# A change to a kernel

A Trainium2 kernel in Tile. Each change is traced through the code before it is run; then its result is given, and at the end why.

## The inputs

From the reference program:

~~~python
D_MODEL = 1024
BATCH = 1
SEQ = 512
DEPTH = 1
HEAD_DIM = 64
D_ATTN = D_MODEL // 2
D_RWKV = D_MODEL - D_ATTN
N_Q_HEADS = D_ATTN // HEAD_DIM
N_KV_HEADS = max(1, N_Q_HEADS // 4)
Q_PER_KV = N_Q_HEADS // N_KV_HEADS
D_KV = N_KV_HEADS * HEAD_DIM
WINDOW = 128
BLOCK = 128
N_BUCKETS = 32
MAX_DISTANCE = 128
N_RWKV_HEADS = D_RWKV // HEAD_DIM
LORA_DECAY = 64
LORA_ICLR = 64
LORA_GATE = 128
RWKV_COLS = 3 * D_RWKV + LORA_DECAY + LORA_ICLR + LORA_GATE
RWKV_SPLITS = (D_RWKV, 2 * D_RWKV, 3 * D_RWKV, 3 * D_RWKV + LORA_DECAY, 3 * D_RWKV + LORA_DECAY + LORA_ICLR)
D_IN = D_ATTN + 2 * D_KV + RWKV_COLS
D_FF = 4 * D_MODEL
CONV_WIDTH = 3
NORM_EPS = 1e-6
GN_EPS = 64e-5
NEG_INF = -1e30
DEPTH_2 = 2
ROT_DIM = HEAD_DIM // 4
ROPE_THETA = 500000.0
Q_BLOCK = 128
EPS = 1e-6
FOX_HEADS = D_MODEL // (2 * HEAD_DIM)
FOX_WIDTH = FOX_HEADS * HEAD_DIM
FOX_FGATE_BIAS = 3.0
DIFF_V_DIM = 2 * HEAD_DIM
DIFF_HEADS = D_MODEL // (2 * DIFF_V_DIM)
DSA_NOPE = HEAD_DIM - ROT_DIM
def setup_inputs(seed=0):
    out = dict(first_inputs(seed))
    for name, value in second_inputs(seed + 1).items():
        if name != "x":
            out[name + "_2"] = value
    return out
def setup_inputs(seed=0):
    import zlib
    import numpy as np
    out = dict(_drawn_inputs(seed))
    spreads = {}
    factors = {'norm_mix_post': 2.691,
     'norm_ffn_pre': 2.943,
     'norm_ffn_post': 3.988,
     'sinks': 4.297,
     'ln_x_g': 3.039,
     'attn_norm_2': 3.798,
     'ffn_norm_2': 4.288,
     'final_norm_2': 2.848,
     'ev_fgate_b_2': 5.496,
     'ev_lambda_q1_2': 3.653,
     'ev_lambda_k1_2': 2.684,
     'ev_subln_2': 7.25,
     'od_kv_norm_2': 8.0,
     'ffn_conv_b_2': 4.213}
    for name, (base, spread) in spreads.items():
        noise = np.random.default_rng([zlib.crc32(name.encode()), seed]).standard_normal(out[name].shape)
        drawn = base * np.exp(spread * noise) if base else spread * noise
        out[name] = __import__('jax').numpy.asarray(drawn.astype(out[name].dtype))
    for name, factor in factors.items():
        out[name] = (out[name] * factor).astype(out[name].dtype)
    return out
~~~

## The kernel

This version passes the check below. Parts that the changes do not touch are left out, as marked.

~~~python
import math
from contextlib import ExitStack, contextmanager
import numpy as np
import concourse.bass as bass
import concourse.tile as tile
from concourse import mybir
from concourse._compat import with_exitstack
F32 = mybir.dt.float32
F32R = mybir.dt.float32r
BF16 = mybir.dt.bfloat16
I32 = mybir.dt.int32
AF = mybir.ActivationFunctionType
OP = mybir.AluOpType
# ... lines 14 to 20 stand in the diff
NB = 4
HD = 64
NEG = -1e30
GONE = -3e38
KAPPA = math.exp(-0.5)
ROT = 16
INV_FREQ = np.array([1.0, 0.1939227432012558, 0.03760603070259094, 0.007292664609849453,
                     0.0014142135623842478, 0.00027424818836152554, 5.3182957344688475e-05,
                     1.0313385246263351e-05], np.float32)
TWO_PI_PARTS = (6.25, 0.033203125, -1.8e-05)
FFN1 = dict(nf=32, chunks=((0, 16), (16, 32)))
FFN2 = dict(nf=22, chunks=((0, 11), (11, 22)))
F1 = {"z": 4, "za": 2, "zu": 2, "u": 3, "gh": 16, "gl": 16, "acc": 8}
F2 = {"z": 4, "za": 2, "zu": 2, "u": 3, "gh": 13, "gl": 13, "acc": 8}
M2 = {"ot": 7, "cT": 4, "aq": 3, "ak": 3, "avt": 3, "p": 4, "pT": 3, "PT": 4, "on": 2, "pre": 2}
# ... lines 36 to 41 left out
def _pv_layout():
    at = 0
    for name, n in (("n_mix_pre", 8), ("n_mix_post", 8), ("n_ffn_pre", 8), ("n_ffn_post", 8), ("shift", 14),
# ... lines 45 to 47 left out
        PV[name] = at
        at += n
    return at
NPV = _pv_layout()
class K:
    def __init__(self, tc, ctx, dbg):
        self.tc, self.nc, self.dbg = tc, tc.nc, dbg or {}
        self.c = ctx.enter_context(tc.tile_pool(name="cst", bufs=1))
        self.xp = ctx.enter_context(tc.tile_pool(name="xp", bufs=1))
        self.w = ctx.enter_context(tc.tile_pool(name="w", bufs=1))
        self.ps = ctx.enter_context(tc.tile_pool(name="ps", bufs=1, space=PSUM))
        self.dr = ctx.enter_context(tc.tile_pool(name="dr", bufs=1, space=DRAM))
        self.n = self.nq = self.nt = self.ns = 0
        self.pairs = None
        self.held = False
        self.spread = False
    @contextmanager
    def phase(self, name, bufs):
        with self.tc.tile_pool(name=name, bufs=1) as self.t:
            self.bufs = bufs
            yield
    def slot(self, name, shape=(P, S), dt=F32, tag=None):
        self.n += 1
        tag = tag or name
        if tag in GLOBAL:
            return self.xp.tile(list(shape), dt, name=f"{name}_{self.n}", tag=tag, bufs=GLOBAL[tag])
        return self.t.tile(list(shape), dt, name=f"{name}_{self.n}", tag=tag, bufs=self.bufs.get(tag, 1))
    def small(self, name, n, dt=F32):
        self.n += 1
        return self.t.tile([P, n], dt, name=f"{name}_{self.n}", tag="s_" + name, bufs=self.bufs.get("s_" + name, 2))
# ... lines 78 to 83 stand in the diff
        return self.ps.tile([P, S], F32, name=f"{tag}_{self.n}", tag=tag, bufs=BANKS[tag])
    def psq(self):
        self.nq += 1
        return self.bank("b" if self.spread and not self.held and self.nq % 3 == 0 else "q")
# ... lines 88 to 95 stand in the diff
    def pstr(self, tag="tr"):
        if tag == "tr":
            self.nt += 1
            tag = "n" if self.held else "na"[self.nt % 2]
        return self.bank(tag)
    def pso(self):
        return self.bank("o")
    def const(self, name, ap, dt=F32):
        t = self.c.tile(list(ap.shape), ap.dtype, name=name)
        self.nc.sync.dma_start(t, ap)
        if dt != ap.dtype:
# ... lines 107 to 113 left out
    def split(self, x, name):
        nc = self.nc
        hi, lo = self.slot(name + "h", dt=F32R), self.slot(name + "l", dt=F32R)
        nc.scalar.activation(hi, x, AF.Copy)
        nc.vector.tensor_tensor(lo, x, hi.bitcast(F32), op=OP.subtract)
        return hi, lo
    def rsqrt(self, v, n):
        nc = self.nc
        i, y, h, t = self.small("ri", n, I32), self.small("ry", n), self.small("rh", n), self.small("rt", n)
# ... lines 123 to 130 left out
    def bcast_rows(self, y, ptag="tr"):
        q = self.pstr(ptag)
        for b in range(y.shape[1]):
            self.nc.tensor.transpose(q[:, b * P:(b + 1) * P], y[:, b:b + 1].to_broadcast([P, P]), self.ident)
# ... lines 135 to 157 left out
    def inv_rms(self, xs, eps, ptag="tr", chains=1, spare=None):
        ss = self.pstr(ptag)
        nb = xs[0].shape[1] // P
        self.sums(ss, 0, self.squares(xs, chains, spare))
# ... lines 162 to 164 left out
    def scale(self, x, t, gm, cols=(0, S)):
# ... lines 166 to 175 left out
    def rstd(self, xs, ptag="tr", chains=1, spare=None):
        return self.keep(self.inv_rms(xs, 1e-6, ptag, chains, spare))
    def keep(self, q):
        bc = self.slot("bc")
        self.nc.scalar.activation(bc, q, AF.Copy)
# ... lines 181 to 185 left out
    def denses(self, qs, ws, rhs, cols=(0, S), ks=None):
# ... lines 187 to 204 left out
    def ahead(self, st, rhs, n, banks=()):
        for q in [self.psq() for _ in range(n)] + [self.bank(b) for b in banks]:
            self.dense(q, st, rhs)
            st.ready.append(q)
    def to_rows(self, x, name, ptag="tr"):
        nc = self.nc
        q = self.pstr(ptag)
        for b in range(NB):
            nc.tensor.transpose(q[:, b * P:(b + 1) * P], x[:, b * P:(b + 1) * P], self.ident)
        o = self.slot(name)
        nc.scalar.activation(o, q, AF.Copy)
        return o
    def ffn(self, x, h, up, down, cw, nf, chunks, act, done, bc=None, parts=((0, S),), mid=None, before=None, after=None):
        nc = self.nc
        if bc is None:
            self.ahead(up, h, CFG["fa"])
            bc = self.rstd(x)
        acc = {}
        for ci, (f0, f1) in enumerate(chunks):
# ... lines 224 to 226 left out
            for f in range(f0, f1):
                z = []
                for part in range(2):
                    q = self.proj(up, h)
# ... lines 231 to 235 left out
                    nc.scalar.activation(y, v, AF.Identity, bias=col(3), scale=col(2))
                    nc.vector.scalar_tensor_tensor(y[:, 1:], v[:, :S - 1], col(1), y[:, 1:], op0=OP.mult, op1=OP.add)
                    nc.vector.scalar_tensor_tensor(y[:, 2:], v[:, :S - 2], col(0), y[:, 2:], op0=OP.mult, op1=OP.add)
# ... lines 239 to 257 left out
            for m in range(8):
                q = self.psq()
                self.dense(q, down, g)
                if ci == 0:
                    acc[m] = self.slot("acc")
                    nc.scalar.activation(acc[m], q, AF.Copy)
                else:
                    nc.vector.tensor_tensor(acc[m], acc[m], q, op=OP.add)
class Fill:
    def __init__(self, k):
        self.k, self.tasks, self.late, self.cur, self.left = k, [], [], None, 0
# ... lines 269 to 300 left out
    def step(self):
# ... lines 302 to 306 left out
        while True:
            if self.cur is None:
                if not self.tasks:
                    return False
                self.cur = self.tasks.pop(0)()
            try:
                next(self.cur)
                self.left -= 1
                return True
            except StopIteration:
                self.cur = None
# ... lines 318 to 338 left out
class Stream:
    def __init__(self, k, ap):
        self.pool = 0
        self.k, self.ap, self.i, self.cur, self.ready, self.raw, self.units = k, ap, 0, None, [], None, []
    def fetch(self):
        k = self.k
        k.n += 1
        raw = k.w.tile([P, 8, P], F32, name=f"raw_{k.n}", tag="raw", bufs=3)
        k.nc.sync.dma_start(raw, self.ap[self.i // 8 + len(self.units)])
        self.raw = raw
    def take(self):
        r = self.i % 8
        if r == 0:
            self.cur = self.units.pop(0) if self.units else self.unit()
        self.i += 1
        n = 8 // len(self.cur[0])
        return tuple(w[r // n][:, r % n] for w in self.cur)
# ... lines 356 to 358 left out
    def unit(self, tags=None):
# ... lines 360 to 362 left out
        raw, self.raw = self.raw, None
        if tags:
            hi, lo = ([k.slot("xw", (P, 4, P), F32R, tag=t) for t in ts] for ts in (tags[:2], tags[2:]))
        else:
            hi = [k.w.tile([P, 8, P], F32R, name=f"wh_{k.n}", tag="wh", bufs=2)]
            lo = [k.w.tile([P, 8, P], F32R, name=f"wl_{k.n}", tag="wl", bufs=2)]
        n = 8 // len(hi)
        for i, (a, b) in enumerate(zip(hi, lo)):
            part = raw[:, i * n:(i + 1) * n]
            nc.scalar.activation(a, part, AF.Copy)
# ... lines 373 to 375 left out
HALVES = ((0, S // 2), (S // 2, S))
EV_LEAD, EV_RATE, HURRY = 14, 4.6, 600
OD_RATE, OD_RATE2 = 5.5, 1.9
def post_add(k, x, y, g, eps, cols, h, g2, i):
    nc = k.nc
    bc = k.inv_rms(y, eps, chains=CFG["yc"][i])
    def apply():
        for m in range(8):
            yc, xc = y[m], x[m][:, cols[0]:cols[1]]
            nc.vector.scalar_tensor_tensor(yc, yc, k.pv[:, g + m:g + m + 1], bc, op0=OP.mult, op1=OP.mult)
            (nc.vector if CFG["xa"][i][m] == "V" else nc.gpsimd).tensor_tensor(xc, xc, yc, op=OP.add)
            k.scale(x[m], h[m], k.pv[:, g2 + m:g2 + m + 1], cols)
    return apply
def boundary(k, x, h, st, applies, banks, tags, post, more=None):
    ws = [[st.take() for _ in range(8)] for _ in banks]
    qs = [k.bank(b) for b in banks]
    heads = []
    for i, cols in enumerate(HALVES):
        c0, c1 = cols
        applies[i]()
        k.denses(qs, ws, h, cols)
        if more:
            more(cols)
        heads.append(k.squares([t[:, c0:c1] for t in x], CFG["xc"][i], tags[i]))
    st.ready += qs
    ss = k.pstr()
    for i in range(2):
        k.sums(ss, 2 * i, heads[i])
    bc = k.keep(k.inv_norm(ss, 4, D, 1e-6))
# ... lines 405 to 411 stand in the diff
    ps2 = ctx.enter_context(k.tc.tile_pool(name="ps2", bufs=1, space=PSUM))
    k.pairs = [ps2.tile([P, 2, S], F32, name=f"s{i}") for i in range(PAIRS)]
    for m in range(8):
        k.dump(f"x1_{m}", x[m])
    nc = k.nc
    k.c = ctx.enter_context(k.tc.tile_pool(name="cst2", bufs=1))
    with k.phase("f1", F1):
        y, applies, nxt, carry = [], [], [], []
        def done(m, q, acc, cols):
            nc.vector.tensor_tensor(acc, acc, q, op=OP.add)
            if cols == HALVES[0]:
# ... lines 423 to 428 left out
        def before(i):
            if i == 1:
                nxt.append(k.stream(I["ev_w_in"]))
                nxt[1].pool = CFG["ev"]
                nxt[1].prepare(CFG["xf"])
# ... lines 434 to 438 left out
        k.ffn(x, h, up, down, PV["cw1"], act=AF.Gelu_apprx_tanh, done=done, bc=bc, parts=HALVES, mid=mid, before=before, after=after, **FFN1)
        h, st = nxt
        q = k.pss()
        bc = boundary(k, x, h, st, applies, CFG["fb"], ("zu", "u"), CFG["fp"], lambda cols: gate_dense(k, q, carry[0], h, cols))
# ... lines 443 to 445 left out
def gate_weights(k, I):
# ... lines 447 to 451 left out
    nc.scalar.activation(wz[:, :, 0:8], wf, AF.Copy)
    nc.vector.tensor_tensor(wz[:, :, 8:16], wf, wz[:, :, 0:8].bitcast(F32), op=OP.subtract)
    return wz
def gate_dense(k, q, wz, h, cols):
    c0, c1 = cols
    for kk in range(8):
        for i in range(2):
            k.nc.tensor.matmul(q[:, c0:c1], wz[:, kk], h[kk][i][:, c0:c1], start=(kk == 0 and i == 0), stop=(kk == 7 and i == 1))
# ... lines 460 to 466 left out
def first_mixer(k, I):
# ... lines 468 to 474 left out
    hw0 = k.small("hw0", 4)
    nc.vector.tensor_scalar(hw0, pv[:, PV["w0"]:PV["w0"] + 4], 0.5, None, op0=OP.mult)
    ha0 = k.small("ha0", 4)
    nc.vector.tensor_scalar(ha0, pv[:, PV["a0"]:PV["a0"] + 4], 0.5, None, op0=OP.mult)
    hka = k.small("hka", 8)
    nc.vector.tensor_scalar(hka[:, 0:4], pv[:, PV["k_a"]:PV["k_a"] + 4], 0.5, None, op0=OP.mult)
    nc.vector.tensor_scalar(hka[:, 4:8], pv[:, PV["k_a"]:PV["k_a"] + 4], -0.5, None, op0=OP.mult)
    st = k.stream(I["w_in"])
    st.pool = CFG["wi"]
    st.fetch()
    x0 = load_x(k, I)
# ... lines 486 to 492 stand in the diff
    gup = k.slot("gup")
    nc.sync.dma_start(gup, I["w_gate_up"])
    blk1 = k.slot("blk1", (P, P + 2))
    nc.sync.dma_start(blk1, I["c_blk"])
    reset = k.slot("reset")
    nc.gpsimd.memset(reset, 1.0)
    nc.gpsimd.memset(reset.rearrange("p (c t) -> p c t", t=C)[:, :, 0:1], 0.0)
    tinit = k.slot("tinit", (P, 8, 32))
    nc.sync.dma_start(tinit, I["c_tinit"])
    msk = k.slot("msk", (P, 2, C))
    nc.sync.dma_start(msk, I["c_rw"])
    oT, SW = {}, {}
# ... lines 505 to 518 stand in the diff
        vec = k.slot("swp")
        nc.vector.tensor_tensor(vec[:8, :384], q[:8, :384], wm[:8, :384], op=OP.add)
        scr = k.dr.tile([8, 384], F32, name="relscr")
        nc.gpsimd.dma_start(scr, vec[:8, :384])
        J = k.slot("J", (P, P))
        nc.gpsimd.dma_start(J, I["c_rev"])
        sk = k.small("sink", 8)
        nc.gpsimd.dma_start(sk, I["sinks"].partition_broadcast(P))
        nsk = k.small("nsink", 8)
        nc.vector.tensor_scalar(nsk, sk, -1.0, None, op0=OP.mult)
        SW.update(sink=sk, nsink=nsk, J=J, scr=scr)
    def shifted(i, name):
        q = k.proj(st, h)
        u = k.slot("u")
        nc.vector.tensor_tensor(u, q, hbc, op=OP.mult)
        y = k.slot(name)
        nc.scalar.activation(y, u, AF.Identity, scale=om[:, i:i + 1])
        nc.vector.scalar_tensor_tensor(y[:, 1:], u[:, :S - 1], pcol("shift", i), y[:, 1:], op0=OP.mult, op1=OP.add)
# ... lines 537 to 544 left out
    def E(n, i=0):
        return dict(V=nc.vector, G=nc.gpsimd, A=nc.scalar)[CFG[n][i]]
    def chunks(t):
        return t.rearrange("p (c t) -> p c t", t=C)
    DP = {}
    def stage_d(j):
        DP[j] = shifted(j, "rkv"), shifted(4 + j, "rkv"), shifted(8 + j, "rkv")
    def stage_a(j):
        r, kt, v = DP[j]
        q = k.pss()
        nc.tensor.matmul(q, lora[0:64, j * P:(j + 1) * P], z[0:64], start=True, stop=True)
        ld = k.slot("ld")
        nc.scalar.activation(ld, q, AF.Tanh, bias=hw0[:, j:j + 1], scale=0.5)
        nc.vector.tensor_scalar(ld, ld, -0.5 * KAPPA, -0.5 * KAPPA, op0=OP.mult, op1=OP.add)
        cs = k.slot("cs")
        nc.vector.tensor_tensor_scan(cs, reset, ld, 0.0, op0=OP.mult, op1=OP.add)
        q = k.pss()
        nc.tensor.matmul(q, lora[64:128, j * P:(j + 1) * P], z[64:128], start=True, stop=True)
        th = k.slot("th")
        nc.scalar.activation(th, q, AF.Tanh, bias=ha0[:, j:j + 1], scale=0.5)
        dec, inv = k.slot("dec"), ld
        nc.scalar.activation(dec, cs, AF.Exp)
        nc.scalar.activation(inv, cs, AF.Exp, scale=-1.0)
        kk, sq = k.slot("kk"), k.slot("ksq")
        (nc.scalar.activation(kk, kt, AF.Copy, scale=pcol("k_k", j)) if CFG["kk"] == "A" else E("kk").tensor_scalar(kk, kt, pcol("k_k", j), None, op0=OP.mult))
        nc.scalar.activation(sq, kk, AF.Square)
        n2 = k.pss()
        for b in range(NB):
# ... lines 573 to 576 left out
        wide = k.slot("kti", (P, 8, 64))
        nc.vector.tensor_copy(wide, y[:, :, None].to_broadcast([P, 8, 64]))
        bc = k.pss()
        for b in range(NB):
            nc.tensor.transpose(bc[:, b * P:(b + 1) * P], wide[:, 2 * b:2 * b + 2].rearrange("p a b -> p (a b)"), k.ident)
        nc.vector.tensor_tensor(kk, kk, bc, op=OP.mult)
        kk3, dec3 = chunks(kk), chunks(dec)
        ar = k.slot("ar", (P, 8, 2, C))
        at3, rt = ar[:, :, 0], ar[:, :, 1]
        nc.vector.scalar_tensor_tensor(at3[:, :, 1:], kk3[:, :, 1:], -1.0, dec3[:, :, :C - 1], op0=OP.mult, op1=OP.mult)
        nc.vector.tensor_scalar(at3[:, :, 0:1], kk3[:, :, 0:1], -1.0, None, op0=OP.mult)
        E("rt").tensor_tensor(rt, chunks(r), dec3, op=OP.mult)
        t1 = k.slot("t1")
        (nc.scalar.activation(t1, th, AF.Identity, scale=hka[:, j:j + 1], bias=hka[:, 4 + j:5 + j]) if CFG["t1"] == "A" else E("t1").tensor_scalar(t1, th, hka[:, j:j + 1], hka[:, 4 + j:5 + j], op0=OP.mult, op1=OP.add))
        nc.vector.scalar_tensor_tensor(kt, t1, 1.0, kt, op0=OP.add, op1=OP.mult)
        E("th").tensor_scalar(th, th, 0.5, 0.5, op0=OP.mult, op1=OP.add)
        bt, kti = sq, k.slot("kti")
        E("bt").tensor_tensor(bt, kk, th, op=OP.mult)
        nc.vector.tensor_tensor(bt, bt, inv, op=OP.mult)
        nc.vector.tensor_tensor(kti, kt, inv, op=OP.mult)
        rk = t1
        nc.vector.scalar_tensor_tensor(rk, r, pcol("r_k", j), kt, op0=OP.mult, op1=OP.mult)
# ... lines 599 to 602 left out
        last = dec3[:, :, C - 1:C].to_broadcast([P, 8, C])
        bh, kh = th, kk
        E("bh").tensor_tensor(chunks(bh), chunks(bt), last, op=OP.mult)
        E("kh").tensor_tensor(chunks(kh), chunks(kti), last, op=OP.mult)
# ... lines 607 to 610 left out
        before, upto = msk[:, 0:1].to_broadcast([P, 2, C]), msk[:, None, 1:2].to_broadcast([P, 2, 2, C])
        for i in range(2):
            for hh in range(2):
                hs = slice(64 * hh, 64 * hh + 64)
                q = k.pss()
                for b2 in range(2):
                    for c in range(2):
# ... lines 618 to 621 left out
                        nc.tensor.matmul(q[cs_, 256 * b2:256 * b2 + 128], bt[hs, ts_], both, start=True, stop=True)
# ... lines 623 to 628 left out
        vt, bht, kht = k.to_rows(v, "vt", "s"), k.to_rows(bh, "bht", "s"), k.to_rows(kh, "kht", "s")
        X = [k.slot("x", (P, 4, 2, 64)) for _ in range(2)]
        q = k.pss()
        at = cs
        (nc.scalar.activation(chunks(at), at3, AF.Copy) if CFG["at"] == "A" else E("at").tensor_copy(chunks(at), at3))
        for b in range(NB):
            nc.tensor.transpose(q[:, b * P:(b + 1) * P], at[:, b * P:(b + 1) * P], k.ident)
        q2 = k.pss()
        for c in range(2):
            cs_ = slice(64 * c, 64 * c + 64)
            for u in range(8):
                nc.tensor.matmul(q2[cs_, u * 64:(u + 1) * 64], aak[cs_, u], vt[cs_, u * 64:(u + 1) * 64], start=True, stop=True)
        for i in range(2):
            nc.scalar.activation(X[i][:, :, 0], q[:, i * 256:(i + 1) * 256].rearrange("p (u d) -> p u d", d=64), AF.Copy)
            nc.scalar.activation(X[i][:, :, 1], q2[:, i * 256:(i + 1) * 256].rearrange("p (u d) -> p u d", d=64), AF.Copy)
        R[j] = dict(aab=aab, aq=aq, vt=vt, bht=bht, kht=kht, X=X, ar=ar, bon=bon, pc=pc)
    def inverse_rows(j):
        s2 = k.dr.tile([4, 32, 8, 32], F32, name=f"s2_{j}")
        M, T = k.slot("invm", (P, 32, 32)), k.slot("invt", (P, 8, 32))
        (nc.scalar.activation(T, tinit, AF.Copy) if CFG["ti"] == "A" else E("ti").tensor_copy(T, tinit))
        ab = R[j]["aab"]
        for o in (32, 96):
            nc.scalar.activation(ab[o:o + 32, :, 0:32], ab[o:o + 32, :, 32:64], AF.Copy)
        nc.vector.transpose(out=M, in_=ab[:, :, 0:32].rearrange("r u c -> r c u")[:, :, None, :].to_broadcast([P, 32, 4, 8]))
        tmp = k.slot("invp", (P, 256))
        for s in range(31):
            a, t = s // 4 + 1, 31 - s
            tv = tmp[:, :a * t].rearrange("p (a t) -> p a t", t=t)
            E("inv", j).tensor_tensor(tv, T[:, :a, s:s + 1].to_broadcast([P, a, t]),
                                    M[:, s + 1:, s:s + 1].rearrange("p t o -> p o t").to_broadcast([P, a, t]), op=OP.mult)
            E("inv", j).tensor_tensor(T[:, :a, s + 1:], T[:, :a, s + 1:], tv, op=OP.add)
        for g in range(4):
            nc.sync.dma_start(s2[g].rearrange("(i g) u c -> (g u) i c", g=4), T[32 * g:32 * g + 32])
        RT = k.slot("RT", (P, 8, P))
        nc.gpsimd.memset(RT, 0.0)
        for s4 in range(4):
            nc.sync.dma_start(RT[32 * s4:32 * s4 + 32, :, 32 * s4:32 * s4 + 32], s2[s4])
        R[j]["RT"] = RT
    def b_bank(j):
        return CFG["bb"][j]
    def o_bank(j):
        return CFG["ob"][j]
    def inverse_join(j):
        RT, ab = R[j]["RT"], R[j]["aab"]
# ... lines 673 to 676 left out
        q = k.pstr(b_bank(j))
# ... lines 678 to 683 left out
        for c in range(2):
            o = 64 * c + 32
            nc.scalar.activation(Q[o:o + 32], q[o:o + 32, :256].rearrange("p (u a) -> p u a", a=32), AF.Copy)
        q = k.pstr(b_bank(j))
# ... lines 688 to 693 left out
        for c in range(2):
            o = 64 * c
            nc.scalar.activation(RT[o:o + 32, :, o + 32:o + 64],
                                 q[o:o + 32, :256].rearrange("p (u a) -> p u a", a=32), AF.Copy)
    RW = {}
    F = [k.slot("F", (P, 4, P)) for _ in range(2)]
    for f in F:
        nc.gpsimd.memset(f, 0.0)
    def stage_b(j):
        r = R[j]
        aq, vt, bht, kht, ar = r["aq"], r["vt"], r["bht"], r["kht"], r["ar"]
        WU = r["X"]
        for i in range(2):
            q = k.pstr(b_bank(j))
            for u in range(4):
                nc.tensor.matmul(q[:, u * P:(u + 1) * P], r["RT"][:, 4 * i + u], WU[i][:, u].rearrange("p a d -> p (a d)"),
                                 start=True, stop=True)
            nc.scalar.activation(WU[i], q.rearrange("p (u a d) -> p u a d", a=2, d=64), AF.Copy)
        for c in range(2):
            cs_ = slice(64 * c, 64 * c + 64)
            q = k.pstr(b_bank(j))
            for hh in range(2):
                hs = slice(64 * hh, 64 * hh + 64)
                for b in range(NB):
# ... lines 718 to 724 left out
            for hh in range(2):
                hs = slice(64 * hh, 64 * hh + 64)
                for i in range(2):
                    nc.scalar.activation(F[i][hs, c:4:2, hs], q[hs, 256 + i * 128:384 + i * 128].rearrange("p (b d) -> p b d", d=64),
                                         AF.Copy)
        qo = k.pstr(o_bank(j))
        S0 = None
        for ch in range(8):
            b, c = divmod(ch, 2)
            cs_ = slice(64 * c, 64 * c + 64)
            if ch < 7:
                q = k.pstr(b_bank(j))
                if ch:
                    nc.tensor.matmul(q[:, :P], F[ch // 4][:, ch % 4], S0, start=True, stop=True)
                for hh in range(2):
                    u = 2 * b + hh
                    hs = slice(64 * hh, 64 * hh + 64)
                    nc.tensor.matmul(q[hs, hs], kht[cs_, u * 64:(u + 1) * 64], vt[cs_, u * 64:(u + 1) * 64],
                                     start=(ch == 0), stop=False, skip_group_check=True)
                    nc.tensor.matmul(q[hs, hs], bht[cs_, u * 64:(u + 1) * 64], WU[u // 4][cs_, u % 4, 1],
                                     start=False, stop=True, skip_group_check=True)
                S1 = k.slot("ST", (P, P))
                if ch == 0:
                    nc.gpsimd.memset(S1, 0.0)
                    for hh in range(2):
                        hs = slice(64 * hh, 64 * hh + 64)
                        nc.vector.tensor_copy(S1[hs, hs], q[hs, hs])
                else:
                    nc.vector.scalar_tensor_tensor(S1, S0, r["pc"][:, ch:ch + 1], q[:, :P], op0=OP.mult, op1=OP.add)
            if ch:
                nc.tensor.matmul(qo[cs_, b * P:(b + 1) * P], ar[:, ch, 1], S0, start=True, stop=True)
            for hh in range(2):
                u = 2 * b + hh
                o = qo[cs_, u * 64:(u + 1) * 64]
                nc.tensor.matmul(o, aq[u // 4][cs_, u % 4, 0], WU[u // 4][cs_, u % 4, 1], start=(ch == 0), stop=False,
                                 skip_group_check=True)
                nc.tensor.matmul(o, aq[u // 4][cs_, u % 4, 1], vt[cs_, u * 64:(u + 1) * 64], start=False,
                                 stop=True, skip_group_check=True)
            S0 = S1
# ... lines 764 to 767 left out
        xc, sq = k.slot("xc", (P, 8, 64)), k.slot("xq", (P, 8, 64))
        nc.vector.tensor_tensor(xc, q3, mu[:, :, None].to_broadcast([P, 8, 64]), op=OP.subtract)
        nc.scalar.activation(sq, xc, AF.Square)
# ... lines 771 to 774 left out
        nc.vector.tensor_tensor(xc, xc, y[:, :, None].to_broadcast([P, 8, 64]), op=OP.mult)
        q = k.pstr(b_bank(j))
        for b in range(NB):
            nc.tensor.transpose(q[:, b * P:(b + 1) * P], xc[:, 2 * b:2 * b + 2].rearrange("p a d -> p (a d)"), k.ident)
        t = k.slot("rwo")
        nc.scalar.activation(t, q, AF.Identity, bias=pcol("ln_b", j), scale=pcol("ln_g", j))
        nc.gpsimd.tensor_tensor(t, t, r["bon"], op=OP.add)
        q = k.pstr(b_bank(j))
        nc.tensor.matmul(q, gup[:, j * P:(j + 1) * P], sg, start=True, stop=True)
        nc.vector.tensor_tensor(t, t, q, op=OP.mult)
        k.dump(f"rw{j}", t)
        RW[j] = t
    def swa(j):
        kt, vt, qt = SW["k"], SW["v"], SW["q", j]
        rv = k.slot("sws", (P, 2, 256))
# ... lines 790 to 811 stand in the diff
            for g in range(2):
# ... lines 813 to 850 stand in the diff
        rhs = [oT[j] for j in range(6)]
        for m in range(8):
            q = k.proj(wo, rhs)
            t = k.slot(("u", "u", "rkv", "rkv", "rkv", "rkv", "rkv", "kti")[m])
            nc.scalar.activation(t, q, AF.Copy)
            y.append(t)
    for tok in CFG["order"].split():
        o, j = tok[0], tok[1:]
        if tok == "PK":
            swa_proj()
        elif o == "F":
            out_first()
        elif o == "I" and CFG["hpi"]:
            with k.tc.high_priority(CFG["hpi"]):
                inverse_rows(int(j))
        elif o == "s":
            oT[int(j)] = k.split(SW["q", int(j)], "h")
        elif o == "r":
            oT[4 + int(j)] = k.split(RW[int(j)], "h")
        else:
            dict(D=stage_d, A=stage_a, I=inverse_rows, J=inverse_join, B=stage_b, S=swa, Q=swa_q)[o](int(j))
# ... lines 872 to 875 left out
    for i, cols in enumerate(HALVES):
        if i == 1:
            up = k.stream(I["w_ffn_up"])
            up.pool = CFG["up"]
            up.prepare(CFG["xm"])
# ... lines 881 to 886 left out
    return x, hn, up, boundary(k, x, hn, up, applies, CFG["mb"], ("sws", "swq"), CFG["mp"])
def finish_rows(k, o, scale=None, tag="h", on="on", ptag="tr"):
    nc = k.nc
    t = k.slot(on, (P, 8, 64))
    o3 = o.rearrange("p (u d) -> p u d", d=64)
    if scale is not None:
        nc.vector.tensor_tensor(t, o3, scale[:, :, None].to_broadcast([P, 8, 64]), op=OP.mult)
    else:
        nc.scalar.activation(t, o3, AF.Copy)
    tf = t.rearrange("p u d -> p (u d)")
    q = k.pstr(ptag)
    for b in range(NB):
        nc.tensor.transpose(q[:, b * P:(b + 1) * P], tf[:, b * P:(b + 1) * P], k.ident)
    return k.split(q, tag)
def rope_tables(k, I, tag):
# ... lines 902 to 908 left out
    pi, ang, n, t = (k.slot(name, dt=dt, tag=tag) for name, dt in (("pi", I32), ("ang", F32), ("nn", F32), ("rt", F32)))
    nc.sync.dma_start(pi, I["positions"].partition_broadcast(P))
    inv = k.const("invf", I["c_freq"])
    nc.vector.tensor_copy(ang, pi)
    nc.vector.tensor_scalar(ang, ang, inv[:, 0:1], None, op0=OP.mult)
# ... lines 914 to 918 left out
    k.cos, k.sin = k.c.tile([P, S], F32, name="cosT"), k.c.tile([P, S], F32, name="sinT")
    nc.scalar.activation(k.sin, ang, AF.Sin, scale=inv[:, 1:2])
# ... lines 921 to 923 left out
    nc.scalar.activation(k.cos, t, AF.Sin, scale=-1.0, bias=half)
# ... lines 925 to 935 left out
def rope(k, q, name, bc, scale=None):
    nc = k.nc
    x = evac(k, q, "pre", bc, scale)
    q = k.pstr()
# ... lines 940 to 952 left out
def plain(k, q, name):
    t = k.slot(name)
    k.nc.scalar.activation(t, q, AF.Copy)
    return t
def scores(k, qq, qt, kt, b, alone=False):
    n = (b + 1) * P
    for hh in range(2):
        hs = slice(64 * hh, 64 * hh + 64)
        k.nc.tensor.matmul(qq[:, hh, :n], qt[hs, b * P:(b + 1) * P], kt[hs, :n], start=True, stop=alone)
def masks(k, qq, mask, at, n):
    for hh in range(2):
        k.nc.tensor.matmul(qq[:, hh, at:n], k.identb, mask, start=False, stop=True)
def rows_T(k, p, b, i, tag="pT"):
    nc = k.nc
    q = k.pstr()
    for kb in range(b + 1):
        nc.tensor.transpose(q[:, kb * P:(kb + 1) * P], p[:, kb * P:(kb + 1) * P], k.ident)
# ... lines 970 to 973 left out
    else:
        nc.scalar.activation(t[:, :n], q[:, :n], AF.Copy)
    return t
def put_T(k, p, b, i, pt, both=False):
    nc = k.nc
    q = k.pstr()
    for kb in range(b + 1):
        nc.tensor.transpose(q[:, kb * P:(kb + 1) * P], p[:, kb * P:(kb + 1) * P], k.ident)
# ... lines 982 to 984 left out
    else:
        nc.scalar.activation(dst, src, AF.Copy)
def values(k, pts, v):
    o = k.pso()
    for kb in range(NB):
        for hh in range(2):
            k.nc.tensor.matmul(o[64 * hh:64 * hh + 64, kb * P:], v(kb, hh), pts[hh][:, 4 * kb:3 * kb + NB].rearrange("p c t -> p (c t)"), start=(kb == 0),
                               stop=(kb == NB - 1), skip_group_check=True)
    return o
def divided(k, o, ls, name, later, put):
    nc = k.nc
    rl = k.small("rl", 8)
    nc.vector.reciprocal(rl, ls)
    wide = k.slot("wide", (P, 8, 64))
    nc.gpsimd.tensor_copy(wide, rl[:, :, None].to_broadcast([P, 8, 64]))
    def turn():
        q = k.pstr()
        for b in range(NB):
            nc.tensor.transpose(q[:, b * P:(b + 1) * P], wide[:, 2 * b:2 * b + 2].rearrange("p a d -> p (a d)"), k.ident)
        w = k.slot("wide")
        nc.scalar.activation(w, q, AF.Copy)
# ... lines 1006 to 1009 left out
def rows_late(k, fill, x, name, put):
    def turn():
        put(k.to_rows(x, name))
    fill.later(3, turn)
def rope_late(k, fill, q, name, bc, scale, put):
    nc = k.nc
    x = evac(k, q, "pre", bc, scale)
    def turn():
        q = k.pstr()
# ... lines 1019 to 1033 left out
def even_layer(k, I, x, h, st, bc, q):
    nc = k.nc
    if h is None:
# ... lines 1037 to 1040 left out
        gate_dense(k, q, wz, h, (0, S))
        k.ahead(st, h, 1)
        bc = k.rstd(x)
# ... lines 1044 to 1052 left out
    def fox(j, n_fill):
        qt, kt, vt = (qkv[j][c] for c in "qkv")
        ls8 = k.small("ls8", 8)
        pts = [k.slot("PT", (P, 13, P)) for _ in range(2)]
        last = []
        def turned():
            b, ps = last.pop(0)
            for hh in range(2):
                put_T(k, ps[hh], b, 2 * b + hh, pts[hh])
        for b in range(NB):
            n = (b + 1) * P
            qq = k.pair()
            scores(k, qq, qt, kt, b)
# ... lines 1066 to 1073 left out
            for hh in range(2):
                p = k.slot("p")
                nc.scalar.activation(p[:, :n], qq[:, hh, :n], AF.Exp, bias=nm[:, hh:hh + 1], accum_out=ls8[:, 2 * b + hh:2 * b + hh + 1])
# ... lines 1077 to 1079 left out
            if b:
                turned()
            pace(n_fill / 2)
        def out():
            o = values(k, pts, lambda kb, hh: vt[:, kb * P + 64 * hh:kb * P + 64 * hh + 64])
            divided(k, o, ls8, "ot", fill.later, lambda t: oT.update({j: k.split(t, "h")}))
        def end():
            turned()
# ... lines 1088 to 1104 left out
    def diff(j, n_fill):
        qt, kt, vt = (qkv[4 + j][c] for c in "qkv")
        ls1 = k.small("ls1", 4)
        acc = []
        def av(b, pT):
            if b == 0:
                acc.append(k.pso())
            o = acc[0]
            for kb in range(b + 1):
                nc.tensor.matmul(o[:, b * P:(b + 1) * P], pT[:, kb * P:(kb + 1) * P], vt[:, kb * P:(kb + 1) * P],
                                 start=(kb == 0), stop=(kb == b))
            if b == NB - 1:
                finish()
        def turned(b, p):
            pT = rows_T(k, p, b, b)
            fill.later(3, lambda: av(b, pT))
        def finish():
            rl = k.small("rl", 4)
            nc.vector.reciprocal(rl, ls1)
            t = k.slot("on", (P, NB, P))
            nc.vector.tensor_tensor(t, acc[0].rearrange("p (b d) -> p b d", d=P), rl[:, :, None].to_broadcast([P, NB, P]), op=OP.mult)
            sq, va = k.slot("osq", (P, NB, P)), k.small("va", 4)
            for b in range(NB):
# ... lines 1128 to 1130 left out
            nc.vector.tensor_tensor(t, t, y[:, :, None].to_broadcast([P, NB, P]), op=OP.mult)
            def turn():
                q = k.pstr()
                for b in range(NB):
                    nc.tensor.transpose(q[:, b * P:(b + 1) * P], t[:, b], k.ident)
# ... lines 1136 to 1146 left out
        for b in range(NB):
# ... lines 1148 to 1150 left out
            scores(k, qq, qt, kt, b)
# ... lines 1152 to 1154 left out
            for hh in range(2):
                p = k.slot("p")
                nc.scalar.activation(p[:, :n], qq[:, hh, :n], AF.Exp, bias=nm[:, hh:hh + 1],
# ... lines 1158 to 1164 left out
            if last:
                turned(*last)
            pace(n_fill / 2)
            last = b, ps[0]
        fill.later(2, lambda: turned(*last))
    with k.tc.manual_schedule(engines={mybir.EngineType.PE}):
# ... lines 1171 to 1184 left out
        q = k.pstr()
        for b in range(NB):
            nc.tensor.transpose(q[:, b * 16:(b + 1) * 16], ft[:16, b * P:(b + 1) * P], k.ident[:16, :16])
        fill.run(EV_LEAD)
        with k.tc.high_priority(HURRY):
            fb = k.small("fb", 8)
            nc.sync.dma_start(fb, I["fgate_b"].partition_broadcast(P))
            zr = k.small("zr", 64)
            nc.scalar.activation(zr, q[:, :64], AF.Copy)
# ... lines 1194 to 1197 left out
            nc.vector.tensor_tensor(z3, z3, fb[:, None, :].to_broadcast([P, NB, 8]), op=OP.add)
            az, e, den, s1, s2, lf = (k.small(n, 32) for n in ("az", "e", "den", "s1", "s2", "lf"))
# ... lines 1200 to 1203 left out
            nc.vector.tensor_tensor(s1, e, den, op=OP.mult)
            nc.vector.tensor_tensor(s2, s1, s1, op=OP.mult)
            nc.vector.tensor_scalar(lf, s2, 2.0 / 19, 2.0 / 17, op0=OP.mult, op1=OP.add)
            for d in (15, 13, 11, 9, 7, 5, 3, 1):
                nc.vector.tensor_tensor(lf, lf, s2, op=OP.mult)
                nc.vector.tensor_scalar(lf, lf, 2.0 / d, None, op0=OP.add)
            nc.vector.tensor_tensor(lf, lf, s1, op=OP.mult)
# ... lines 1211 to 1213 left out
            for b in range(1, NB):
                nc.vector.tensor_tensor(pb[:, 8 * b:8 * b + 8], pb[:, 8 * b - 8:8 * b], lf[:, 8 * b - 8:8 * b], op=OP.add)
        q = k.pstr()
# ... lines 1217 to 1219 left out
        nc.scalar.activation(cc, q[:, :32], AF.Copy)
        nc.scalar.activation(ch, cc, AF.Copy)
# ... lines 1222 to 1225 left out
        for g in range(2):
            L, Rr = k.slot("cL", (P, NB, 4, 32)), k.slot("cR", (P, NB, 4, 32))
# ... lines 1228 to 1236 left out
        for src, dst in srcs:
            q = k.pstr()
            for b in range(NB):
                nc.tensor.transpose(q[:, b * P:(b + 1) * P], src[:, b].rearrange("p i r -> p (i r)"), k.ident)
            t = k.slot("cT", dt=F32R)
            nc.scalar.activation(t, q, AF.Copy)
# ... lines 1243 to 1255 left out
        fill.until(lambda: 7 in oT and not fill.tasks and fill.cur is None)
# ... lines 1257 to 1264 left out
def odd_layer(k, I, x):
# ... lines 1266 to 1268 left out
    k.ahead(st, h, CFG["oa"])
    bc = k.rstd(x)
# ... lines 1271 to 1273 left out
    nc.scalar.activation(ikd[0:64], t0[0:64], AF.Copy)
    nc.scalar.activation(ikd[64:128], t0[0:64], AF.Copy)
    q = k.pstr()
    for b in range(NB):
        nc.tensor.transpose(q[:, b * P:(b + 1) * P], t0[:, b * P:(b + 1) * P], k.ident)
    iw = k.small("iw", 16)
    nc.scalar.activation(iw.rearrange("p (b i) -> p b i", i=4), q.rearrange("p (b c) -> p b c", c=P)[:, :, 80:84], AF.Copy, scale=0.5)
    iq = [rope(k, k.proj(st, h), "kf", bc) for _ in range(2)]
    sel = {}
    for b in range(1, NB):
        n = (b + 1) * P
        sc = k.slot("isc")
        for i in range(4):
            if i % 2 == 0:
                qq, rl = k.pair(), k.slot("irl", (P, 2, S))
# ... lines 1289 to 1305 left out
    for j in range(4):
        q = k.pstr()
# ... lines 1308 to 1311 left out
    for b in range(NB):
        q = k.pstr()
# ... lines 1314 to 1316 left out
    def topk(b):
        n = (b + 1) * P
        sc = sel[b]
        def one(r):
# ... lines 1321 to 1323 left out
            if r == 15:
                sb = k.slot("selb", (P, S), BF16)
# ... lines 1326 to 1340 left out
    def stick(j, n_fill):
        qt, kt, vt = (qkv[j][c] for c in "qkv")
        pts = [k.slot("PT", (P, 13, P)) for _ in range(2)]
        last = []
        def turned():
            b, a = last.pop(0)
            for hh in range(2):
                put_T(k, a[:, hh], b, 2 * b + hh, pts[hh], True)
        for b in range(NB):
            n = (b + 1) * P
            qq = k.pair()
            scores(k, qq, qt, kt, b)
            masks(k, qq, k.strictb, b * P, n)
            a, r = k.slot("e", (P, 2, S)), k.slot("sg", (P, 2, S))
# ... lines 1355 to 1363 left out
            if b:
                turned()
            pace(n_fill / 2)
        def out():
            o = values(k, pts, lambda kb, hh: vt[:, kb * P + 64 * hh:kb * P + 64 * hh + 64])
# ... lines 1369 to 1372 left out
        def end():
            turned()
            fill.later(2, out)
        fill.later(2, end)
    def dsa(j, n_fill):
        qt, kt = cq[j], kfull[j]
        ls8 = k.small("ls8", 8)
        pts = [k.slot("PT", (P, 13, P)) for _ in range(2)]
        last = []
        def turned():
            b, p = last.pop(0)
            for hh in range(2):
                put_T(k, p[:, hh], b, 2 * b + hh, pts[hh])
        for b in range(NB):
            n = (b + 1) * P
            qq = k.pair()
            scores(k, qq, qt, kt, b)
# ... lines 1390 to 1392 left out
            p = k.slot("e", (P, 2, S))
            for hh in range(2):
                nc.scalar.activation(p[:, hh, :n], qq[:, hh, :n], AF.Exp, bias=nm[:, hh:hh + 1], accum_out=ls8[:, 2 * b + hh:2 * b + hh + 1])
            last.append((b, p))
            pace(n_fill / 2)
            if b:
                turned()
            pace(n_fill / 2)
        def out():
            o = values(k, pts, lambda kb, hh: vd[kb][:, (2 * j + hh) * 64:(2 * j + hh + 1) * 64])
            divided(k, o, ls8, "on", fill.later, lambda t: oT.update({j: k.split(t, "h")}))
        def end():
            turned()
# ... lines 1406 to 1409 left out
    with k.tc.manual_schedule(engines={mybir.EngineType.PE}):
# ... lines 1411 to 1431 left out
        fill.until(lambda: 3 in oT and not fill.tasks and fill.cur is None)
# ... lines 1433 to 1438 left out
def ffn2(k, I, x, layer, out=None):
    nc = k.nc
    def done(m, q, acc, cols):
        xc = x[m][:, cols[0]:cols[1]]
        nc.gpsimd.tensor_tensor(xc, xc, acc, op=OP.add)
        nc.vector.tensor_tensor(xc, xc, q, op=OP.add)
        if cols[1] == S:
# ... lines 1446 to 1456 left out
    k.ffn(x, k.scaled(x, PV[f"ffn_n{layer}"]), k.stream(I[f"ffn_up{layer}"]), k.stream(I[f"ffn_down{layer}"]), PV[f"cw{2 + layer}"], act=AF.Silu,
          done=done, parts=HALVES if out is not None else ((0, S),), after=after if out is not None else None, **FFN2)
# ... lines 1459 to 1465 left out
def net(ctx, tc, I, out, dbg=None, stages=(1, 2, 3)):
    nc = tc.nc
    k = K(tc, ctx, dbg)
    k.ident = k.const("ident", I["c_ident"])
# ... lines 1470 to 1474 left out
    nc.vector.tensor_copy(k.identb, k.ident)
# ... lines 1476 to 1478 left out
    else:
# ... lines 1480 to 1482 left out
        k.c = ctx.enter_context(tc.tile_pool(name="cst2", bufs=1))
# ... lines 1484 to 1499 left out
def _units(w, cols, rows=None):
    w = np.asarray(w)
    kt = w.shape[0] // P
    parts = []
    for c in cols:
        blk = w[:, c] if len(c) == P else np.concatenate([w[:, c], np.zeros((w.shape[0], P - len(c)), w.dtype)], 1)
        parts.append(blk.reshape(kt, P, P))
# ... lines 1507 to 1622 left out
    I = {n: nc.dram_tensor(f"in_{n}", v.shape, mybir.dt.from_np(v.dtype), kind="ExternalInput").ap()
         for n, v in arrays.items()}
# ... lines 1625 to 1630 left out
~~~

## The check

Each version is built for the chip and then run in the instruction-level simulator with its race detector on. The run must end, and the outputs must be finite and agree with the reference within bounds. A version can fail by a data race, a semaphore race, a deadlock, NaN or inf, wrong values, a read of memory that it has not written, or a refusal by the build. The simulator fills memory that was never written with NaN and refuses most reads of bytes that still belong to an earlier tile. Tile gives a tile its slot at its first write; tiles of one tag take their slots in the order in which the code first writes them, while other ready work may be reordered; a deadlock over slots is found when the kernel is built.

## Change 1, to the kernel above

~~~diff
--- before.py
+++ after.py
@@ -14,7 +14,7 @@
 AX = mybir.AxisListType
 PSUM = bass.MemoryType.PSUM
 DRAM = bass.MemoryType.DRAM
-CFG = {'order': 'D0 PK A0 D1 Q0 Q1 I0 A1 I1 J0 B0 Q2 S0 Q3 D2 A2 J1 I2 S1 B1 S2 J2 D3 s0 S3 A3 I3 r1 J3 s2 s1 B2 s3 B3 r0 r2 r3 F', 'inv': 'VVVV', 'rt': 'G', 'bt': 'G', 'bh': 'G', 'kh': 'G', 'kk': 'V', 't1': 'V', 'th': 'G', 'at': 'A', 'ti': 'A', 'sh': 'V', 'bb': 'bbbs', 'ob': 'onno', 'fa': 2, 'oa': 2, 'yc': [1, 1], 'xc': [1, 1], 'xa': ['GVGGGGVV', 'GVGGVGGV'], 'ev': 0, 'mb': 'qqb', 'fb': 'qqb', 'rc': 1, 'xm': [('ld', 'cs', 'th', 'dec')], 'xf': [('z', 'z', 'z', 'z')], 'mp': 'on', 'fp': 'os', 'rkv': 5, 'wo0': 0, 'wo1': 0, 'up': 0, 'wi': 0, 'spare': '', 'ahead': 'bno|a', 'hpi': 200, 'uact': 'A'}
+CFG = {'order': 'D0 PK A0 D1 Q0 Q1 I0 A1 I1 J0 B0 Q2 S0 Q3 D2 A2 J1 I2 S1 B1 S2 J2 D3 s0 S3 A3 I3 r1 J3 s2 s1 B2 s3 B3 r0 r2 r3 F', 'inv': 'VVVV', 'rt': 'G', 'bt': 'G', 'bh': 'G', 'kh': 'G', 'kk': 'V', 't1': 'V', 'th': 'G', 'at': 'A', 'ti': 'A', 'sh': 'V', 'bb': 'bbbs', 'ob': 'nnnw', 'fa': 2, 'oa': 2, 'yc': [1, 1], 'xc': [1, 1], 'xa': ['GVGGGGVV', 'GVGGVGGV'], 'ev': 0, 'mb': 'qqb', 'fb': 'qqb', 'rc': 1, 'xm': [('ld', 'cs', 'th', 'dec')], 'xf': [('z', 'z', 'z', 'z')], 'mp': 'on', 'fp': 'os', 'rkv': 5, 'wo0': 0, 'wo1': 0, 'up': 0, 'wi': 0, 'spare': '', 'ahead': 'bno|a', 'hpi': 200, 'uact': 'A'}
 P = 128
 S = 512
 D = 1024
@@ -78,6 +78,8 @@
     def bank(self, tag):
         if tag == "s":
             return self.pss()
+        if tag == "w":
+            return self.two()[:, 0]
         if PAIRS == 2 and tag in "ab":
             return self.pairs[1][:, "ab".index(tag)]
         self.n += 1
@@ -88,8 +90,11 @@
     def pss(self):
         self.ns += 1
         if self.pairs is None:
-            return self.p1.tile([P, S], F32, name=f"s_{self.ns}", tag="s", bufs=2)
+            return self.bank("ao"[self.ns % 2])
         return self.pairs[0][:, self.ns % 2]
+    def two(self):
+        self.ns += 2
+        return self.p1.tile([P, 2, S], F32, name=f"w_{self.ns}", tag="w", bufs=1)
     def pair(self):
         self.ns += 1
         return self.pairs[self.ns % PAIRS]
@@ -405,7 +410,7 @@
     k.ahead(st, h, 0, post)
     return bc
 M1 = {"u": 2, "rkv": 5, "bon": 2, "aab": 2, "vt": 2, "bht": 2, "kht": 2, "ar": 2, "RT": 1, "rq": 2, "rwo": 2,
-      "sws": 2, "swp": 2, "swq": 4, "F": 2, "ST": 3, "s_hw0": 1, "s_om": 1, "s_ha0": 1, "s_hka": 1, "s_pc": 2}
+      "sws": 2, "swp": 1, "swq": 4, "F": 2, "ST": 3, "s_hw0": 1, "s_om": 1, "s_ha0": 1, "s_hka": 1, "s_pc": 2}
 def first_block(k, I, ctx):
     with k.phase("m1", dict(M1, rkv=CFG["rkv"])), k.tc.tile_pool(name="ps1", bufs=1, space=PSUM) as k.p1:
         x, h, up, bc = first_mixer(k, I)
@@ -486,7 +491,7 @@
     h = k.scaled(x0, PV["n_mix_pre"])
     k.ahead(st, h, 2, banks=list(CFG["ahead"].split("|")[0]))
     nc.sync.dma_start(k.pv[:, PV["cw1"]:], I["pv"][:, PV["cw1"]:])
-    hbc = k.rstd(x0, "s", CFG["rc"], CFG["spare"] or None)
+    hbc = k.rstd(x0, "w", CFG["rc"], CFG["spare"] or None)
     k.ahead(st, h, 0, banks=list((CFG["ahead"] + "|").split("|")[1]))
     lora = k.slot("lora")
     nc.sync.dma_start(lora, I["lora"])
@@ -505,14 +510,14 @@
     def swa_proj():
         SW["k"] = evac(k, k.proj(st, h), "swk", hbc)
         v = evac(k, k.proj(st, h), "u", hbc)
-        SW["v"] = k.to_rows(v, "swv", "a")
+        SW["v"] = k.to_rows(v, "swv", "w")
     def swa_q(j):
         SW["q", j] = evac(k, k.proj(st, h), "swq", hbc, 0.125)
     def swa_table():
         oh, rb = k.slot("sws"), k.small("rb", 8)
         nc.gpsimd.dma_start(oh[:32, :384], I["c_onehot"])
         nc.gpsimd.dma_start(rb[:32], I["rel_bias"])
-        q = k.pstr("a")
+        q = k.pstr("w")
         nc.tensor.matmul(q[:8, :384], rb[:32, :8], oh[:32, :384], start=True, stop=True)
         wm = k.slot("sws")
         nc.gpsimd.dma_start(wm[:8, :384], I["c_win"])
@@ -790,22 +795,22 @@
         for g in range(2):
             src = SW["scr"][j + 4 * g]
             nc.gpsimd.dma_start(rv[:, g], bass.AP(tensor=src.tensor, offset=src.offset, ap=[[1, P], [1, 256]]))
-        q = k.pstr("a")
+        q = k.pstr("w")
         nc.tensor.matmul(q, SW["J"], rv.rearrange("p g k -> p (g k)"), start=True, stop=True)
         bias = k.slot("swb", (P, 2, 256))
         nc.scalar.activation(bias, q.rearrange("p (g k) -> p g k", g=2), AF.Copy)
         sk, nk_ = SW["sink"][:, j:j + 5:4], SW["nsink"][:, j:j + 5:4]
         es, ls = k.small("es", 8), k.small("ls", 8)
-        o = k.pso()
+        pts = k.slot("swt", (P, 2, 7, P))
         def probs(b):
             k0 = max(b - 1, 0)
             nk = (b + 1 - k0) * P
             s = k.slot("sws", (P, 2, 256))
+            q = k.two()
             for g in range(2):
                 gs = slice(64 * g, 64 * g + 64)
-                q = k.pstr("a")
-                nc.tensor.matmul(q[:, :nk], qt[gs, b * P:(b + 1) * P], kt[gs, k0 * P:k0 * P + nk], start=True, stop=True)
-                nc.vector.tensor_tensor(s[:, g, :nk], q[:, :nk], bias[:, g, 256 - nk:], op=OP.add)
+                nc.tensor.matmul(q[:, g, :nk], qt[gs, b * P:(b + 1) * P], kt[gs, k0 * P:k0 * P + nk], start=True, stop=True)
+            nc.vector.tensor_tensor(s[:, :, :nk], q[:, :, :nk], bias[:, :, 256 - nk:], op=OP.add)
             mx = es[:, 2 * b:2 * b + 2]
             nc.vector.tensor_reduce(mx, s[:, :, :nk], axis=AX.X, op=OP.max, negate=True)
             nc.vector.tensor_tensor(mx, mx, nk_, op=OP.min)
@@ -813,38 +818,38 @@
                 i = 2 * b + g
                 nc.scalar.activation(s[:, g, :nk], s[:, g, :nk], AF.Exp, bias=mx[:, g:g + 1], accum_out=ls[:, i:i + 1])
             return s
-        def values(b, s):
-            k0 = max(b - 1, 0)
-            nn = b + 1 - k0
-            nk = nn * P
-            q = k.pstr("a")
+        def turned(b, s):
+            nn = b + 1 - max(b - 1, 0)
+            q = k.pstr("w")
             for g in range(2):
                 for kb in range(nn):
                     nc.tensor.transpose(q[:, (g * nn + kb) * P:(g * nn + kb + 1) * P], s[:, g, kb * P:(kb + 1) * P], k.ident)
-            pT = k.slot("swp")
-            nc.scalar.activation(pT[:, :2 * nk], q[:, :2 * nk], AF.Copy)
-            for g in range(2):
-                for kb in range(nn):
-                    nc.tensor.matmul(o[:, (2 * b + g) * 64:(2 * b + g + 1) * 64], pT[:, (g * nn + kb) * P:(g * nn + kb + 1) * P],
-                                     vt[:, (k0 + kb) * P + 64 * g:(k0 + kb) * P + 64 * g + 64], start=(kb == 0), stop=(kb == nn - 1))
+            nc.scalar.activation(pts[:, :, max(2 * b - 1, 0):2 * b + 1], q[:, :2 * nn * P].rearrange("p (g c t) -> p g c t", g=2, t=P), AF.Copy)
         prev = probs(0)
         for b in range(NB):
             cur = prev
             if b + 1 < NB:
                 prev = probs(b + 1)
-            values(b, cur)
+            turned(b, cur)
         nc.vector.tensor_tensor(es.rearrange("p (b g) -> p b g", g=2), es.rearrange("p (b g) -> p b g", g=2),
                                 sk[:, None, :].to_broadcast([P, NB, 2]), op=OP.add)
         nc.scalar.activation(es, es, AF.Exp)
         nc.vector.tensor_tensor(ls, ls, es, op=OP.add)
         nc.vector.reciprocal(ls, ls)
-        t = k.slot("swp", (P, 8, 64))
-        nc.vector.tensor_tensor(t, o.rearrange("p (u d) -> p u d", d=64), ls[:, :, None].to_broadcast([P, 8, 64]), op=OP.mult)
-        tf = t.rearrange("p u d -> p (u d)")
-        q = k.pstr("a")
+        wide = k.slot("sws", (P, 8, 64))
+        nc.gpsimd.tensor_copy(wide, ls[:, :, None].to_broadcast([P, 8, 64]))
+        oq = k.two()
+        for kb in range(NB):
+            for g in range(2):
+                n = min(2, NB - kb)
+                nc.tensor.matmul(oq[64 * g:64 * g + 64, 0, kb * P:(kb + n) * P], vt[:, kb * P + 64 * g:kb * P + 64 * g + 64],
+                                 pts[:, g, 2 * kb:2 * kb + n].rearrange("p c t -> p (c t)"), start=(kb == 0), stop=(kb == NB - 1),
+                                 skip_group_check=True)
         for b in range(NB):
-            nc.tensor.transpose(q[:, b * P:(b + 1) * P], tf[:, b * P:(b + 1) * P], k.ident)
-        nc.scalar.activation(qt, q, AF.Copy)
+            nc.tensor.transpose(oq[:, 1, b * P:(b + 1) * P], wide[:, 2 * b:2 * b + 2].rearrange("p a d -> p (a d)"), k.ident)
+        w = k.slot("swp")
+        nc.scalar.activation(w, oq[:, 1], AF.Copy)
+        nc.vector.tensor_tensor(qt, oq[:, 0], w, op=OP.mult)
     wo = k.stream(I["w_out"])
     y = []
     def out_first():
~~~

### Trace

1. The diff, in order.
   - `CFG['ob']` goes from 'onno' to 'nnnw': the long-lived `qo` bank of `stage_b` for j=0 and j=3.
   - `bank` gains tag "w", which returns `self.two()[:, 0]`.
   - `pss` before `pairs` exists now alternates banks a and o. `two()` is a [P, 2, S] PSUM tile, tag w, bufs=1.
   - `M1` "swp" goes from 2 to 1.
   - `rstd(x0, ...)`, `to_rows(v, "swv", ...)` and the `swa_table` bank move to w.
   - `swa`: score banks become `two()`; new `pts` [P,2,7,P] (tag swt); `turned` replaces `values`; the output is built transposed in `oq`; `wide` is on sws, `w` on swp.

2. PSUM space. `ps1` held tag s, two tiles of 512*4 = 2048 B, which is two banks. It now holds one tile of 2*512*4 = 4096 B, again two banks. No [P, S] tile of tag s is made any more, because `bank("s")` calls `pss`, which calls `bank("ao"[...])`. The branch `if PAIRS == 2 and tag in "ab"` would index `self.pairs`, still None in this phase, yet the old code used "a" here, so `PAIRS` is not 2. The total does not grow.

3. Do a and o still hold `ahead` results when `pss` first wants them? `ahead` appends q, q, b, n, o and later a to `st.ready`. D0 takes three projections, PK two, and the two lora projections (z and sg, built in left-out lines but needed by `z[0:64]` and `sg`) take two: seven consumers for six ready tiles, assuming `proj` pops `ready`, whose body is left out. The first `pss` in the order string is in A0, after PK. Its write waits for the evacuation of those tiles, which needs only `hbc`. `hbc` comes through w, which no ready tile occupies. No cycle.

4. Does fixed alternation put two live `pss` tiles in one bank? In `stage_a`, `q` (transposed `at`) and `q2` are live together and are consecutive calls, so one is a and the other o. The printed others (ld, th, n2, bc, the four trips of the i/hh loop, three `to_rows`) are read before the second call after them. `two()` adds 2 to `ns`, so the parity stands. Lines 599 to 602 and 623 to 628 are left out; nothing printed keeps one of their banks alive.

5. Is w, with one buffer, ever wanted while still live?
   - `rstd`: `ss` is filled, reduced to a small statistic, and then a broadcast bank is wanted. `bcast_rows` transposes `y`, a product of `ss`, so the reads of `ss` are traced first, as far as the left-out body allows.
   - `swa`, j=0: J product, read into `bias`; `probs(0)`, read by one add; `probs(1)`; `turned(0)`, read by one copy; `probs(2)`; and so on to `turned(3)`, then `oq`. Each tile's last reader is traced before the next `two()`.
   - `stage_b(3)` holds `qo` through eight chunks. The order after S3 is A3 I3 r1 J3 s2 s1 B2 s3 B3, and its other banks come from "s", hence a and o. No w request falls inside.
   - `ob` 'n' for B0 sits alone: `stage_b(0)` asks only b besides.

6. The SBUF tags in that loop. sws has two slots: rv, s0, s1, s2, s3, wide. s2 needs s0's slot, freed by `turned(0)`, which is traced before `probs(2)`; its w tile precedes that of `probs(2)` too. s3 needs s1, freed by `turned(1)`. `wide` follows `turned(3)`. For the next j, `rv` takes a slot freed by old reads. swp has one slot: `vec` is read by the DMA to `scr`, and each `w` by the final multiply; never two at once. swt has one slot, released by the `pts` matmuls of the previous j. The chain always runs backward.

7. Indices of `pts`. The copy of block b goes to columns `max(2*b-1,0):2*b+1`: b=0 to 0:1; b=1 to 1:3; b=2 to 3:5; b=3 to 5:7. The source width is 2*nn*128, 256 for b=0 and 512 otherwise, split (g, nn, 128), matching. The reader takes `2*kb:2*kb+n`: kb=0 takes 0,1, which are (b0,kb0) and (b1,kb0); kb=1 takes 2,3, which are (b1,kb1) and (b2,kb1); kb=2 takes 4,5; kb=3 has n=1 and takes 6. Every column is written first, and each is the right key block.

8. Accumulation in `oq[:, 0]`. Only kb=0 has start, and it writes columns 0:256. Do columns 256:512 add onto stale data? kb=1 writes 128:384, kb=2 writes 256:512, kb=3 writes 384:512, all with start=False. The Trainium skill's PSUM page says a first matmul clears the written-bits over the whole 2 KiB bank on the quadrants written, and a later one overwrites where the bit is clear. So 256:384 is overwritten at kb=1 and added at kb=2; 384:512 is overwritten at kb=2 and added at kb=3. Group g=0 uses partitions 0-63 and g=1 uses 64-127, separate quadrants, so g=1's start spares g=0. Successive kb overlap by 128 columns, so dependencies keep them in order. The transposes land in `oq[:, 1]`, another bank, and cannot clear these bits.

9. Values. `vt` block is [key, d], `pts` is [key, query], so the result is [64g+d, token]. `wide[:, 2b:2b+2]` flattened is (g, d), its transpose [64g+d, query], with `ls` indexed 2b+g. The product into `qt` has the layout of the removed transpose. `es`, added and exponentiated, still precedes the reciprocal.

10. Operand legality. The GpSimd copy reads and writes SBUF only. The score add reads one PSUM tensor, `q[:, :, :nk]`, with [P,2,nk] on all sides; each matmul stays in one bank (nk at most 256). The final multiply has one PSUM input, `oq[:, 0]`, as `w` was copied to SBUF. All PSUM data is fp32. An output starting at partition 64 with 64 columns is a valid column tile. The two-bank tile's reads by ScalarE and VectorE follow the PE writes through tracked tiles.

11. SBUF growth: `pts` adds 2*7*128*4 = 7168 B and swp gives back 2048 B, net 5120 B per partition. `GLOBAL` and several tags are left out, so the total cannot be formed; this remains open.

12. Weighing. No printed line leads to a fault. The riskiest new access is the partly started accumulation in `oq[:, 0]`; `start=(kb == 0)` closes it, since it clears the whole bank's bits for its quadrants before columns 256:512 are first written. The remaining doubts are the 5120 B and the left-out users of a and o. The expectation is that the version builds, runs and agrees.

Verdict before the run: it passes the check (chance of passing: 83 in 100).

### Result

The version passed the check. It also gave the right result on a Trainium2 chip.

## Why change 1 passed

A near version deadlocked:

~~~text
DeadlockException: Deadlock detected!
Tile RT_193_1162 (needed by I-1163, InstMemset from kernel.py::668) is waiting for a slot of tag 'RT' of pool 'm1' (bufs=1); all of that tag's slots are held by RT_149_910.
Tile invt_191_1090 (needed by I-1091, InstActivation from kernel.py::653) is waiting for a slot of tag 'invt' of pool 'm1' (bufs=1); all of that tag's slots are held by invt_147_838.
Tile o_40_298 (needed by I-321, InstMatmult from kernel.py::157) is waiting for a slot of tag 'o' of pool 'ps' (bufs=1); all of that tag's slots are held by o_35_148.
[cut]
~~~

From that version to this one:

~~~diff
--- before.py
+++ after.py
@@ -492,5 +492,5 @@
     k.ahead(st, h, 2, banks=list(CFG["ahead"].split("|")[0]))
     nc.sync.dma_start(k.pv[:, PV["cw1"]:], I["pv"][:, PV["cw1"]:])
-    hbc = k.rstd(x0, "s", CFG["rc"], CFG["spare"] or None)
+    hbc = k.rstd(x0, "w", CFG["rc"], CFG["spare"] or None)
     k.ahead(st, h, 0, banks=list((CFG["ahead"] + "|").split("|")[1]))
     lora = k.slot("lora")
~~~

The riskiest place is the start of `first_mixer`. `k.ahead(st, h, 2, banks=list(CFG["ahead"].split("|")[0]))` parks projections in two psq banks and in b, n and o. The consumers traced later scale them by `hbc`, so none of those banks is freed before `hbc` exists. The bank used to compute `hbc` must therefore not be one of them.

The change makes `pss` return `self.bank("ao"[self.ns % 2])`. With `ns` at 1 that is o. The near version kept `k.rstd(x0, "s", ...)`, and its message fits: `o_40_298` waits for the only slot of tag o, held by `o_35_148`, likely the `ahead` tile, and `o_40_298` likely the sum of squares. The statistic waits for the bank, the bank for its reader, the reader for the statistic. The RT and invt entries are likely later work stuck behind this cycle.

The one differing line, `hbc = k.rstd(x0, "w", ...)`, takes the bank from `two()`, pool `ps1`, tag w, which no `ahead` tile holds. Before the change "s" was safe for a like reason: its two slots were in `ps1` under their own tag. The one-slot wait comes from the message, the bank choice from the code. The near version has no program for a chip; this version was right on one.

The trace in hindsight. Step 3 decided it: "`hbc` comes through w, which no ready tile occupies." That is the line the near version lacks, although the trace did not work out that the first "s" request would have landed in o. Recounted: six parked tiles, seven consumers, 4096 bytes for w, seven `pts` columns per g, net 5120 bytes of SBUF. Steps 3, 4 and 5 leaned on left-out lines: how `proj` pops `ready`, the lora projections, the other `pss` users, and the tail of `inv_rms`, which must release `ss` before a second w request. The pass settles the 5120-byte space doubt and the a and o doubt for the build; the correct chip run covers the accumulation of step 8.

To carry over. When a helper's private PSUM banks are replaced by shared tags, check whether tiles parked in those tags wait for a value that is itself computed through the helper; here the statistic needed a bank that no parked tile holds.
